# A change to a kernel

A Trainium2 kernel in Tile for eight cores. Each change is traced through the code before it is run; then its result is given, and at the end why.

## The inputs

From the reference program:

~~~python
D_MODEL = 2048
BATCH = 1
SEQ = 256
DEPTH = 1
MIX_WIDTH = D_MODEL
ATTN_WIDTH = MIX_WIDTH // 2
CONV_WIDTH = MIX_WIDTH - ATTN_WIDTH
HEAD_DIM = 128
N_HEADS = ATTN_WIDTH // HEAD_DIM
CONV_GROUP = 128
N_CONV_GROUPS = CONV_WIDTH // CONV_GROUP
CONV_K = 3
IN_WIDTH = 3 * ATTN_WIDTH + 3 * CONV_WIDTH
MOBA_BLOCK = 256
MOBA_TOPK = 3
Q_CHUNK = 32
D_FF = 5632
FFN_CONV_K = 3
EPS = 1e-6
NEG_INF = -1e30
kernel_name = "hybrid_moba_shortconv_convffn_block"
_drawn_inputs = setup_float32
def setup_float32(seed: int = 0) -> dict:
    key = jax.random.key(0)
    ks = jax.random.split(key, 20)
    f32 = jnp.float32
    nrm = lambda k, shape, s: jax.random.normal(k, shape, f32) * s
    gain = lambda k, shape: 1.0 + 0.02 * jax.random.normal(k, shape, f32)
    return {
        "x": jax.random.normal(ks[0], (BATCH, SEQ, D_MODEL), f32),
        "c": jax.random.normal(ks[1], (BATCH, D_MODEL), f32),
        "w_ada": nrm(ks[2], (DEPTH, D_MODEL, 6 * D_MODEL), 0.5 * D_MODEL ** -0.5),
        "b_ada": nrm(ks[3], (DEPTH, 6 * D_MODEL), 0.02),
        "norm1_g": gain(ks[4], (DEPTH, D_MODEL)),
        "w_in": nrm(ks[5], (DEPTH, D_MODEL, IN_WIDTH), D_MODEL ** -0.5),
        "q_norm_g": gain(ks[6], (DEPTH, HEAD_DIM)),
        "k_norm_g": gain(ks[7], (DEPTH, HEAD_DIM)),
        "conv_w": nrm(ks[8], (DEPTH, CONV_K, CONV_WIDTH), CONV_K ** -0.5),
        "conv_b": nrm(ks[9], (DEPTH, CONV_WIDTH), 0.02),
        "attn_out_g": gain(ks[10], (DEPTH, ATTN_WIDTH)),
        "conv_out_g": gain(ks[11], (DEPTH, CONV_WIDTH)),
        "w_out": nrm(ks[12], (DEPTH, MIX_WIDTH, D_MODEL), MIX_WIDTH ** -0.5),
        "norm2_g": gain(ks[13], (DEPTH, D_MODEL)),
        "w_ffn_up": nrm(ks[14], (DEPTH, D_MODEL, 2 * D_FF), D_MODEL ** -0.5),
        "ffn_conv_w": nrm(ks[15], (DEPTH, FFN_CONV_K, 2 * D_FF), FFN_CONV_K ** -0.5),
        "ffn_conv_b": nrm(ks[16], (DEPTH, 2 * D_FF), 0.02),
        "w_ffn_down": nrm(ks[17], (DEPTH, D_FF, D_MODEL), D_FF ** -0.5),
    }
def setup_float32(seed=0):
    import zlib
    import numpy as np
    out = dict(_drawn_inputs(seed))
    spreads = {}
    factors = {'norm1_g': 7.366,
     'q_norm_g': 8.0,
     'k_norm_g': 8.0,
     'conv_b': 8.0,
     'attn_out_g': 8.0,
     'conv_out_g': 8.0,
     'norm2_g': 8.0,
     'ffn_conv_b': 8.0}
    for name, (base, spread) in spreads.items():
        noise = np.random.default_rng([zlib.crc32(name.encode()), seed]).standard_normal(out[name].shape)
        drawn = base * np.exp(spread * noise) if base else spread * noise
        out[name] = __import__('jax').numpy.asarray(drawn.astype(out[name].dtype))
    for name, factor in factors.items():
        out[name] = (out[name] * factor).astype(out[name].dtype)
    return out
def setup_inputs():
    return {k: jnp.asarray(v).astype(jnp.bfloat16) for k, v in setup_float32(0).items()}
~~~

## The kernel

This version passes the check below. Parts that the changes do not touch are left out, as marked.

~~~python
from contextlib import ExitStack
import numpy as np
import concourse.bass as bass
from concourse import mybir
from concourse.masks import make_identity
MESH = ("core_a", "core_b", "hbm")
QUAD = ("core_b", "hbm")
BF = mybir.dt.bfloat16
F32 = mybir.dt.float32
F16 = mybir.dt.float16
ALU = mybir.AluOpType
ACTF = mybir.ActivationFunctionType
AX = mybir.AxisListType
ENG = mybir.EngineType
EPS = 1e-6
NEG = -1e30
IN_FLIGHT_US = 2.9
LN_SET = "natural_log_exp_and_others"
SILU_SET = "silu_and_others"
def input_shard_spec():
    return {
        "norm1_g": (None, MESH),
        "norm2_g": (None, MESH),
        "w_in": (None, None, "core_a"),
        "conv_w": (None, None, QUAD),
        "conv_b": (None, QUAD),
        "attn_out_g": (None, QUAD),
        "conv_out_g": (None, QUAD),
        "w_out": (None, None, MESH),
        "w_ffn_down": (None, MESH, None),
    }
def kernel(tc, ins, outs):
    nc = tc.nc
    pid = nc.sync.partition_id()
# ... lines 35 to 37 left out
    with ExitStack() as es:
# ... lines 39 to 41 left out
        adap = es.enter_context(tc.sbuf_pool(name="adap", bufs=2))
        bigp = es.enter_context(tc.sbuf_pool(name="bigp", bufs=1))
        xbp = es.enter_context(tc.sbuf_pool(name="xbp", bufs=4))
        psum = es.enter_context(tc.psum_pool(name="psum", bufs=7))
        psum1 = es.enter_context(tc.psum_pool(name="psum1", bufs=1))
        def ct(shape, dt, name):
            return const.tile(shape, dt, name=name)
        def ps(name, dt=F32):
            return psum.tile([128, 512 if dt == F32 else 1024], dt, name=name, tag="ps")
        mm = nc.tensor.matmul
        def ts(eng, o, i, s1, s2=0.0, op0=ALU.mult, op1=ALU.bypass):
            return eng.tensor_scalar(out=o, in0=i, scalar1=s1, scalar2=s2, op0=op0, op1=op1)
        def tt(eng, o, a, b, op):
            return eng.tensor_tensor(out=o, in0=a, in1=b, op=op)
        def stt(o, a, s, b, op0=ALU.mult, op1=ALU.mult):
            return nc.vector.scalar_tensor_tensor(out=o, in0=a, scalar=s, in1=b, op0=op0, op1=op1)
        modg = ct([128, 8, 4], F32, "modg")
        ag_mix = [ct([128, 8, 256], BF, f"ag_mix{j}") for j in range(2)]
        ag_rows = ct([8, 256], F32, "ag_rows")
        ag_x2 = [ct([128, 8, 258], BF, f"ag_x2_{j}") for j in range(2)]
        ag_rows2 = ct([8, 256], F32, "ag_rows2")
        PIECES = [(0, 0, 128), (0, 128, 128), (1, 0, 128), (1, 128, 64), (1, 192, 64)]
        rrecv = [ct([128, 8, w], BF, f"rrecv{i}") for i, (_, _, w) in enumerate(PIECES)]
        fin = [ct([128, 8, 256], BF, f"fin{t}") for t in range(2)]
        nc.scalar.preload_act_table_set(SILU_SET)
        c_sb = ct([128, 16], BF, "c_sb")
        r1 = ct([8, 256], BF, "r1")
        r2 = ct([8, 256], BF, "r2")
        r3 = ct([8, 768], BF, "r3")
        roles = ct([128, 2], F32, "roles")
# ... lines 72 to 75 left out
        nc.scalar.dma_start(out=c_sb[:], in_=ins["c"][0].rearrange("(p kt) -> p kt", p=128))
        bada = ins["b_ada"].rearrange("o (m r c) -> (o m) r c", m=6, r=8)
        nc.scalar.dma_start(out=r2[0:6, :], in_=bada[:, bass.ds(pid_a, 1), :].rearrange("m o c -> m (o c)"))
        nc.scalar.dma_start(out=r2[6:7, :], in_=ins["norm1_g"][:, :])
        nc.scalar.dma_start(out=r2[7:8, :], in_=ins["norm2_g"][:, :])
        ident = ct([128, 128], BF, "ident")
# ... lines 82 to 96 left out
        def load(o, i, us):
            d = nc.sync.dma_start(out=o, in_=i)
            total, dep = 0.0, None
            for prev, pus in reversed(bulk):
                total += pus
                if total >= IN_FLIGHT_US:
                    dep = prev
                    break
            if dep is not None and len(bulk) >= 6:
                tc.add_manual_dep(
                    d.ins, dep.ins.name,
                    mybir.DependencyInfo(mybir.DependencyClass.Sync, mybir.DependencyReason.DATA),
                    reason="bulk window")
            bulk.append((d, us))
        wad = ins["w_ada"][0].rearrange("(p kt) (m r c) -> p kt m r c", p=128, m=6, r=8)
        wada = {}
        def load_ada(m):
            w = adap.tile([128, 16, 256], BF, name=f"wada{m}", tag="wada")
            for h in range(4):
                load(w[:, h * 4:h * 4 + 4, :],
                     wad[:, h * 4:h * 4 + 4, m, bass.ds(pid, 1), :].rearrange("p k o c -> p k (o c)"), 0.8)
            wada[m] = w
        x_sb = [xbp.tile([128, 2048], BF, name=f"x_sb{t}", tag="xb") for t in range(2)]
# ... lines 120 to 123 left out
        w_in = bigp.tile([128, 16, 3, 256], BF, name="w_in", tag="big")
# ... lines 125 to 132 left out
        w_out = ct([128, 16, 256], BF, "w_out")
# ... lines 134 to 137 left out
        load_ada(2)
        load_ada(4)
        load_ada(3)
        wu = ins["w_ffn_up"][0].rearrange("(r j p) (h s c) -> p j r h s c", p=128, j=2, h=2, s=8)
        w_upA = ct([128, 16, 2, 384], BF, "w_upA")
        w_upB = ct([128, 16, 2, 320], BF, "w_upB")
        for w, c0, cw in ((w_upA, 0, 384), (w_upB, 384, 320)):
            for q in range(4):
                for h in range(2):
                    load(w[:, q * 4:q * 4 + 4, h, :],
                         wu[:, q // 2, (q % 2) * 4:(q % 2) * 4 + 4, h, bass.ds(pid, 1), c0:c0 + cw]
                         .rearrange("p r o c -> p r (o c)"), cw / 320.0)
        ident16 = ct([128, 128], F16, "ident16")
        nc.vector.tensor_copy(out=ident16[:], in_=ident[:])
        onesd = ct([128, 128], BF, "onesd")
        nc.vector.memset(onesd[:], 1.0 / 128)
        ones1 = ct([128, 1], BF, "ones1")
        nc.vector.memset(ones1[:], 1.0)
        ones8b = ct([8, 128], F32, "ones8b")
        nc.vector.memset(ones8b[:], 1.0 / 2048)
        selA = ct([8, 128], F32, "selA")
        selC = ct([8, 128], F32, "selC")
# ... lines 160 to 172 left out
        nc.gpsimd.affine_select(out=selC[:], in_=selC[:], compare_op=ALU.is_ge, fill=0.0,
                                base=-4, pattern=[[0, 128]], channel_multiplier=1)
        def rsqrt(dst, src, tmp, scale=1.0):
            nc.scalar.activation(out=tmp, in_=src, func=ACTF.Ln, bias=eps_t[0:src.shape[0]], scale=scale)
            nc.scalar.activation(out=dst, in_=tmp, func=ACTF.Exp, scale=-0.5)
        small = psum1.tile([128, 512], F32, name="small")
        silu_c = ct([128, 16], F32, "silu_c")
        silu_p = ct([128, 16, 2], BF, "silu_p")
# ... lines 181 to 186 left out
        xs = [xbp.tile([128, 2048], F16, name=f"xs{t}", tag="xb") for t in range(2)]
# ... lines 188 to 192 left out
        tp = ps("tp_par", BF)
        for j in range(2):
            nc.tensor.transpose(tp[:, 8 * j:8 + 8 * j], r2[:, j * 128:(j + 1) * 128], ident[0:8, 0:8])
        nc.vector.tensor_copy(out=par[:, 0:16], in_=tp[:, 0:16])
        p2 = par[:, 0:16].rearrange("p (j m) -> p j m", j=2)
        xT = [psum.tile([128, 4, 256], F16, name=f"xT{g}", tag="ps") for g in range(4)]
        for t in range(2):
            for kt in range(16):
                nc.tensor.transpose(xT[kt // 4][:, kt % 4, t * 128:(t + 1) * 128],
                                    xs[t][:, kt * 128:(kt + 1) * 128], ident16[:])
        mods = ct([128, 12], F32, "mods")
        def gemv(m):
            for j in range(2):
                col = m * 2 + j
                for kt in range(16):
                    mm(small[:, 2 * col:2 * col + 2], lhsT=wada[m][:, kt, j * 128:(j + 1) * 128],
                       rhs=silu_p[:, kt, :], start=(kt == 0), stop=(kt == 15))
            nc.vector.tensor_reduce(out=mods[:, 2 * m:2 * m + 2],
                                    in_=small[:, 4 * m:4 * m + 4].rearrange("p (j h) -> p j h", h=2),
                                    op=ALU.add, axis=AX.X)
        msend = ct([128, 4], F32, "msend")
        mtmp = ct([128, 4], F32, "mtmp")
        gemv(1)
        tt(nc.vector, mtmp[:, 0:2], mods[:, 2:4], p2[:, :, 1], ALU.add)
        stt(msend[:, 0:2], mtmp[:, 0:2], 1.0, p2[:, :, 6], ALU.add, ALU.mult)
        gemv0b = ps("gemv0b")
        for kt in range(16):
            for j, o in ((0, small[:, 0:2]), (1, gemv0b[:, 0:2])):
                mm(o, lhsT=wada[0][:, kt, j * 128:(j + 1) * 128], rhs=silu_p[:, kt, :],
                   start=(kt == 0), stop=(kt == 15))
# ... lines 223 to 225 left out
        groups = [list(range(8))]
# ... lines 227 to 229 left out
        sems = iter(cc.sems)
        def bcast(dst, src, pat="R p f -> S p R f"):
            s = next(sems)
            n = cc.remote_dma_broadcast_einops(dst, src, remote_sem=s, repeat=pat)
            cc.wait_inc(s, n, acquire=[dst])
        bcast(modg[:], msend[:])
        nc.vector.tensor_copy(out=r3[:, 704:768], in_=r3[:, 640:704])
        for j in range(2):
            nc.tensor.transpose(tp[:, 64 + 8 * j:72 + 8 * j], r1[:, j * 128:(j + 1) * 128], ident[0:8, 0:8])
        for i in range(5):
            nc.tensor.transpose(tp[:, 80 + 8 * i:88 + 8 * i], r3[:, i * 128:(i + 1) * 128], ident[0:8, 0:8])
        nc.tensor.transpose(tp[:, 120:128], r3[:, 640:768], ident[0:8, 0:8])
        par2 = ct([128, 64], F32, "par2")
        nc.vector.tensor_copy(out=par2[:], in_=tp[:, 64:128])
        p1 = par2[:, 0:16].rearrange("p (j q) -> p j q", j=2)
        p3 = par2[:, 16:64].rearrange("p (i q) -> p i q", q=8)
        gains = ct([128, 2, 2], F32, "gains")
        for b in range(2):
            ts(nc.vector, gains[:, b, :], p1[:, :, 4 + b], roles[:, b:b + 1])
        dconv = ct([128, 2, 3, 128], BF, "dconv")
        for j in range(2):
            for k in range(3):
                ts(nc.vector, dconv[:, j, k, :], ident[:], p1[:, j, k:k + 1])
        hT = ct([128, 16, 256], F16, "hT")
        for kt in range(16):
            r, j = kt // 2, kt % 2
            src = xT[kt // 4][:, kt % 4, :]
            if kt % 2 == 0 or kt in (5,):
                ts(nc.vector, hT[:, kt, :], src, modg[:, r, j:j + 1], modg[:, r, 2 + j:3 + j], ALU.mult, ALU.add)
            else:
                nc.scalar.activation(out=hT[:, kt, :], in_=src, func=ACTF.Identity,
# ... lines 261 to 263 left out
        def at(shape, dt, name):
            return att.tile(shape, dt, name=name)
        qk = [ps(f"qk{j}") for j in range(2)]
        vps = ps("vps")
        kss = ps("kss")
        def proj(o, m, j, kts):
            for kt in kts:
                mm(o, lhsT=w_in[:, kt, m, j * 128:(j + 1) * 128], rhs=hT[:, kt, :],
                   start=(kt == 0), stop=(kt == 15))
        qsq = [at([128, 256], BF, f"qsq{j}") for j in range(2)]
        ksq = [at([128, 256], BF, f"ksq{j}") for j in range(2)]
        qg = [at([128, 256], F16, f"qg{j}") for j in range(2)]
        kn = [at([128, 256], F16, f"kn{j}") for j in range(2)]
        krs = [at([128, 256], F32, f"krs{j}") for j in range(2)]
# ... lines 278 to 280 left out
        S = [None, None]
        mx = at([128, 4], F32, "mx")
        nmx = at([128, 4], F32, "nmx")
        p_sb = [at([128, 384], BF, f"p_sb{j}") for j in range(2)]
        psumr = at([128, 4], F32, "psumr")
        rinv = at([128, 4], F32, "rinv")
        pn = [at([128, 384], BF, f"pn{j}") for j in range(2)]
        v16 = [at([128, 256], BF, f"v16{j}") for j in range(2)]
        vT = [at([128, 256], BF, f"vT{j}") for j in range(2)]
        pT_sb = [at([128, 384], BF, f"pT_sb{j}") for j in range(2)]
        cv = [at([128, 256], F32, f"cv{j}") for j in range(2)]
        cvs = krs
        msq = [at([128, 2, 256], BF, f"msq{j}") for j in range(2)]
        mix = [at([128, 256], BF, f"mix{j}") for j in range(2)]
        def scores(j):
            S[j] = s = ps(f"S{j}")
            mm(s[:, 0:128], lhsT=qg[j][:, 0:128], rhs=kn[j][:, 0:128], start=True, stop=False)
            mm(s[:, 0:128], lhsT=ident[:], rhs=mask[:], start=False, stop=True)
            mm(s[:, 128:384], lhsT=qg[j][:, 128:256], rhs=kn[j][:, 0:256], start=True, stop=False)
            mm(s[:, 256:384], lhsT=ident[:], rhs=mask[:], start=False, stop=True)
        def kstat(j):
            mm(kss[:, j * 256:(j + 1) * 256], lhsT=onesd[:], rhs=ksq[j][:], start=True, stop=True)
        def knorm(j):
            rsqrt(krs[j][:], kss[:, j * 256:(j + 1) * 256], krs[j][:])
            stt(kn[j][:], qk[j][:, 256:512], p1[:, 0, 7:8], krs[j][:])
        BLK = ((0, 128), (128, 384))
        def softmax(j):
            for b, (lo, hi) in enumerate(BLK):
                nc.vector.reduce_max(out=mx[:, 2 * j + b:2 * j + b + 1], in_=S[j][:, lo:hi], axis=AX.X)
            stt(nmx[:, 2 * j:2 * j + 2], mx[:, 2 * j:2 * j + 2], -1.0, rsqs[:, 2 * j:2 * j + 2])
            for b, (lo, hi) in enumerate(BLK):
                c = slice(2 * j + b, 2 * j + b + 1)
                nc.scalar.activation(out=p_sb[j][:, lo:hi], in_=S[j][:, lo:hi], func=ACTF.Exp, bias=nmx[:, c],
                                     scale=rsqs[:, c], accum_out=psumr[:, c])
        def pnorm(j):
            nc.vector.reciprocal(out=rinv[:, 2 * j:2 * j + 2], in_=psumr[:, 2 * j:2 * j + 2])
            for b, (lo, hi) in enumerate(BLK):
                ts(nc.vector, pn[j][:, lo:hi], p_sb[j][:, lo:hi], rinv[:, 2 * j + b:2 * j + b + 1])
        for kt in range(16):
            for j in range(2):
                mm(qk[j][:, 0:256], lhsT=w_in[:, kt, 0, j * 128:(j + 1) * 128], rhs=hT[:, kt, :],
                   start=(kt == 0), stop=(kt == 15))
        for j in range(2):
            nc.scalar.activation(out=qsq[j][:], in_=qk[j][:, 0:256], func=ACTF.Square)
            ts(nc.vector, qg[j][:], qk[j][:, 0:256], p1[:, 0, 6:7])
        proj(qk[0][:, 256:512], 1, 0, range(16))
# ... lines 327 to 330 left out
        nc.scalar.activation(out=ksq[0][:], in_=qk[0][:, 256:512], func=ACTF.Square)
        rsqrt(rsq[:], small[:, 64:68], rsq[:], 1.0 / 128)
        ts(nc.vector, rsqs[:], rsq[:], sm_scale)
        proj(qk[1][:, 256:512], 1, 1, range(8))
        kstat(0)
        knorm(0)
        proj(qk[1][:, 256:512], 1, 1, range(8, 16))
        nc.scalar.activation(out=ksq[1][:], in_=qk[1][:, 256:512], func=ACTF.Square)
        proj(vps[:, 0:256], 2, 0, range(8))
        kstat(1)
        scores(0)
        proj(vps[:, 0:256], 2, 0, range(8, 16))
        knorm(1)
        softmax(0)
        nc.scalar.copy(out=v16[0][:], in_=vps[:, 0:256])
        proj(vps[:, 256:512], 2, 1, range(8))
        scores(1)
        proj(vps[:, 256:512], 2, 1, range(8, 16))
        pnorm(0)
        tt(nc.vector, z[0][:, 2:258], v16[0][:], qk[0][:, 256:512], ALU.mult)
        vp = ps("vp", BF)
        for b in range(2):
            nc.tensor.transpose(vp[:, b * 128:(b + 1) * 128], v16[0][:, b * 128:(b + 1) * 128], ident[:])
        for i in range(3):
            nc.tensor.transpose(vp[:, 512 + i * 128:640 + i * 128], pn[0][:, i * 128:(i + 1) * 128], ident[:])
        softmax(1)
        nc.scalar.copy(out=vT[0][:], in_=vp[:, 0:256])
        nc.vector.tensor_copy(out=pT_sb[0][:], in_=vp[:, 512:896])
        cvp = ps("cvp")
        def conv3(j):
            for k in range(3):
                mm(cvp[:, j * 256:(j + 1) * 256], lhsT=dconv[:, j, k, :], rhs=z[j][:, k:k + 256],
                   start=(k == 0), stop=(k == 2))
        o_ps = ps("o_ps")
        def attn_out(j):
            o = o_ps[:, j * 256:(j + 1) * 256]
            mm(o, lhsT=vT[j][:, 0:128], rhs=pT_sb[j][:, 0:256], start=True, stop=False)
            mm(o_ps[:, j * 256 + 128:j * 256 + 256], lhsT=vT[j][:, 128:256], rhs=pT_sb[j][:, 256:384],
               start=False, stop=True)
        def conv_out(j):
            stt(cv[j][:], cvp[:, j * 256:(j + 1) * 256], p1[:, j, 3:4], qsb[j][:], ALU.add, ALU.mult)
            ts(nc.gpsimd, cvs[j][:], cv[j][:], gains[:, 1, j:j + 1])
        def mix_out(j):
            stt(mix[j][:], o_ps[:, j * 256:(j + 1) * 256], gains[:, 0, j:j + 1], cvs[j][:], ALU.mult, ALU.add)
            bcast(ag_mix[j][:], mix[j][:])
        def mix_sq(j):
            nc.scalar.activation(out=msq[j][:, 0, :], in_=o_ps[:, j * 256:(j + 1) * 256], func=ACTF.Square,
                                 scale=roles[:, 0:1])
            nc.scalar.activation(out=msq[j][:, 1, :], in_=cv[j][:], func=ACTF.Square, scale=roles[:, 1:2])
        qsb = [at([128, 256], F32, f"qsb{j}") for j in range(2)]
        nc.scalar.copy(out=qsb[0][:], in_=qk[0][:, 0:256])
        nc.scalar.copy(out=v16[1][:], in_=vps[:, 256:512])
        nc.scalar.copy(out=qsb[1][:], in_=qk[1][:, 0:256])
        conv3(0)
        attn_out(0)
        conv_out(0)
        tt(nc.vector, z[1][:, 2:258], v16[1][:], qk[1][:, 256:512], ALU.mult)
        mix_out(0)
        vp1 = ps("vp1", BF)
        for b in range(2):
            nc.tensor.transpose(vp1[:, b * 128:(b + 1) * 128], v16[1][:, b * 128:(b + 1) * 128], ident[:])
        pnorm(1)
        conv3(1)
        for i in range(3):
            nc.tensor.transpose(vp1[:, 512 + i * 128:640 + i * 128], pn[1][:, i * 128:(i + 1) * 128], ident[:])
        nc.scalar.copy(out=vT[1][:], in_=vp1[:, 0:256])
        nc.vector.tensor_copy(out=pT_sb[1][:], in_=vp1[:, 512:896])
        mix_sq(0)
        conv_out(1)
        attn_out(1)
        mix_out(1)
        mix_sq(1)
        rows = ps("rows")
        for n in range(4):
            mm(rows[0:1, 0:256], lhsT=ones1[:], rhs=msq[n // 2][:, n % 2, :], start=(n == 0), stop=(n == 3))
# ... lines 406 to 408 left out
        att_cm.__exit__(None, None, None)
        work = es.enter_context(tc.sbuf_pool(name="work", bufs=2, reuse_waits="tile"))
        mg = ct([128, 8], F32, "mg")
        gemv(2)
# ... lines 413 to 418 left out
        xo = ct([128, 2, 256], F32, "xo")
        nc.scalar.copy(out=xo[:], in_=xo_ps[:, 0:512].rearrange("p (j t) -> p j t", j=2))
        acc = [[ps(f"acc{b}{c}") for c in range(2)] for b in range(2)]
        def outproj(j):
            for b in range(2):
                for c in range(2):
                    for q in range(4):
                        r = b * 4 + q
                        mm(acc[b][c][:, 0:256], lhsT=w_out[:, j * 8 + r, c * 128:(c + 1) * 128],
                           rhs=ag_mix[j][:, r, :], start=(j == 0 and q == 0), stop=(j == 1 and q == 3))
        outproj(0)
        tot = ps("tot")
        gemv(4)
        outproj(1)
        for b, sel in ((0, selA), (1, selC)):
            mm(tot[:, b * 256:(b + 1) * 256], lhsT=sel[:], rhs=ag_rows[:], start=True, stop=True)
        rsm = ct([128, 512], F32, "rsm")
        rsqrt(rsm[:], tot[:], rsm[:])
# ... lines 437 to 440 left out
        xoA = ct([128, 2, 256], F32, "xoA")
        for c in range(2):
            ts(nc.gpsimd, xoA[:, c, :], xo[:, c, :], mg[:, 2 + c:3 + c])
        gemv(3)
        x2s = [ct([128, 258], BF, f"x2s{j}") for j in range(2)]
# ... lines 446 to 448 left out
        for c in range(2):
            ta = work.tile([128, 256], F32, name="ta")
            tb = work.tile([128, 256], F32, name="tb")
# ... lines 452 to 456 left out
            if c == 0:
                tt(nc.vector, mg[:, 4:6], mods[:, 6:8], p2[:, :, 3], ALU.add)
            nc.vector.tensor_copy(out=x2s[c][:, 256:258], in_=mg[:, 4 + c:5 + c].to_broadcast([128, 2]))
# ... lines 460 to 474 left out
        def upA(n):
            for s in n:
                for i in range(6):
                    mm(uA[i][:, 0:257], lhsT=w_upA[:, s, i % 2, (i // 2) * 128:(i // 2 + 1) * 128],
                       rhs=ag_x2[s // 8][:, s % 8, 0:257], start=(s == 0), stop=(s == 15))
# ... lines 480 to 485 left out
        nc.scalar.copy(out=rows2_sb[:], in_=rt2[0:1, 0:256])
# ... lines 487 to 506 left out
        def up_evac(u, dt, name, tag):
            y = work.tile([128, 258], dt, name=name, tag=tag, bufs=1)
            tt(nc.vector, y[:, 2:258], u[:, 0:256], rs2[:], ALU.mult)
            ts(nc.vector, y[:, 0:2], u[:, 256:257].to_broadcast([128, 2]), -1.0)
            return y
        def up_const(u, ws, b):
            cst = work.tile([128, 1], F32, name="cst", bufs=6)
            stt(cst[:], u[:, 256:257], ws, b, ALU.mult, ALU.add)
            return cst
# ... lines 516 to 521 left out
        def upB(i, half):
            if i not in uB:
                uB[i] = ps(f"uB{i}")
            for s in range(half * 8, half * 8 + 8):
                lhs = (w_mix[:, s, :, :].rearrange("p h c -> p (h c)") if i == 4 else
                       w_upB[:, s, i % 2, (i // 2) * 128:(i // 2 + 1) * 128])
                mm(uB[i][:, 0:257], lhsT=lhs, rhs=ag_x2[s // 8][:, s % 8, 0:257], start=(s == 0), stop=(s == 15))
        w_mix = xbp.tile([128, 16, 2, 64], BF, name="w_mix", tag="xb")
# ... lines 530 to 534 left out
        for q in range(3):
            uo = []
            for h in range(2):
                y, cst = yA[2 * q + h], cA[2 * q + h]
                u = work.tile([128, 256], F32, name="uo", tag=f"uo{h}")
# ... lines 540 to 544 left out
            sg = work.tile([128, 256], F32, name="sg")
# ... lines 546 to 548 left out
        def evacB(i):
            yB[i] = up_evac(uB[i], F16, f"yB{i}", f"yB{i}")
            if i < 4:
                h, q = i % 2, 3 + i // 2
                cB[i] = up_const(uB[i], wsum[:, h * 6 + q:h * 6 + q + 1], p3[:, q, 6 + h:7 + h])
            else:
                cB[i] = up_const(uB[i], wsum[:, 5:6], wsum[:, 11:12])
        def convB(i):
            o = ps(f"cB{i}")
            for k in range(3):
                mm(o[:, 0:256], lhsT=dB[:, i, k, :], rhs=yB[i][:, k:k + 256], start=(k == 0), stop=(k == 2))
            return o
        def gateB(i, og, ou):
            sg = work.tile([128, 256], F32, name="sg")
            if i < 4:
                nc.scalar.activation(out=sg[:], in_=og[:, 0:256], func=ACTF.Silu, bias=cB[i][:])
                stt(hid[3 + i // 2][:], ou[:, 0:256], cB[i + 1][:], sg[:], ALU.add, ALU.mult)
            else:
                nc.scalar.activation(out=sg[64:128], in_=og[0:64, 0:256], func=ACTF.Silu, bias=cB[i][0:64])
                stt(hid[5][:], og[64:128, 0:256], cB[i][64:128], sg[64:128], ALU.add, ALU.mult)
        w_dn = bigp.tile([128, 6, 2048], BF, name="w_dn", tag="big")
# ... lines 570 to 580 left out
        c0, c1 = convB(0), convB(1)
# ... lines 582 to 589 left out
        def down(t, p, ks):
            if (t, p) not in dn:
                dn[t, p] = ps(f"dn{t}{p}")
            o = dn[t, p][:].rearrange("q (d c) -> q d c", d=8)
            for k in ks:
                pr = 64 if k == 5 else 128
                w = w_dn[0:pr, k, :].rearrange("q (d c) -> q d c", d=8)[:, :, p * 64:(p + 1) * 64]
                mm(o, lhsT=hid[k][:, t * 128:(t + 1) * 128], rhs=w, start=(k == 0), stop=(k == 5))
        rs_tiles = [xbp.tile([128, 8, 256], BF, name=f"rsend{t}", tag="xb") for t in range(2)]
        rsend = [rs_tiles[t][:].rearrange("q d c -> q (d c)")[:, o * 8:(o + w) * 8].rearrange("q (d c) -> q d c", d=8)
                 for t, o, w in PIECES]
        def evac_down(t, p, piece, eng):
            _, o, w = PIECES[piece]
            dst = rsend[piece][:, :, p * 64 - o:p * 64 - o + 64]
            src = dn[t, p][:].rearrange("q (d c) -> q d c", d=8)
            if eng == 0:
                nc.vector.tensor_copy(out=dst, in_=src)
            else:
                nc.scalar.copy(out=dst, in_=src)
        def a2a(piece):
            s = next(sems)
            n = cc.remote_dma_broadcast_einops(rrecv[piece][:], rsend[piece], remote_sem=s,
                                               rearrange="R p S f -> S p R f")
            cc.wait_inc(s, n, acquire=[rrecv[piece][:]])
# ... lines 614 to 634 left out
        nc.scalar.copy(out=x2tok[:], in_=xt_ps[:].rearrange("p (t c) -> p t c", t=2))
# ... lines 636 to 650 left out
        def reduce_piece(i):
            t, o, w = PIECES[i]
            acc_ = ps(f"red{i}")
            for r in range(8):
                mm(acc_[:, 0:w], lhsT=ident[:], rhs=rrecv[i][:, r, :], start=(r == 0), stop=(r == 7))
            tmp = work.tile([128, 128], F32, name="rtmp")
            tt(nc.vector, tmp[:, 0:w], acc_[:, 0:w], g2b[:, o:o + w], ALU.mult)
            tt(nc.vector, fs[i][:], tmp[:, 0:w], x2tok[:, t, o:o + w], ALU.add)
            bcast(fin[t][:, :, o:o + w], fs[i][:])
        def store(t):
            nc.sync.dma_start(out=out[t * 128:(t + 1) * 128, :].rearrange("p (r c) -> p r c", r=8), in_=fin[t][:])
# ... lines 662 to 674 left out
~~~

## The check

Each version is built for the chip and then run in the instruction-level simulator with its race detector on. The run must end, and the outputs must be finite and agree with the reference within bounds. A version can fail by a data race, a semaphore race, a deadlock, NaN or inf, wrong values, a read of memory that it has not written, or a refusal by the build. The simulator fills memory that was never written with NaN and refuses most reads of bytes that still belong to an earlier tile. Tile gives a tile its slot at its first write; tiles of one tag take their slots in the order in which the code first writes them, while other ready work may be reordered; a deadlock over slots is found when the kernel is built.

## Change 1, to the kernel above

~~~diff
--- before.py
+++ after.py
@@ -63,8 +63,9 @@
         PIECES = [(0, 0, 128), (0, 128, 128), (1, 0, 128), (1, 128, 64), (1, 192, 64)]
         rrecv = [ct([128, 8, w], BF, f"rrecv{i}") for i, (_, _, w) in enumerate(PIECES)]
         fin = [ct([128, 8, 256], BF, f"fin{t}") for t in range(2)]
+        c_sb = ct([128, 16], BF, "c_sb")
+        nc.scalar.dma_start(out=c_sb[:], in_=ins["c"][0].rearrange("(p kt) -> p kt", p=128))
         nc.scalar.preload_act_table_set(SILU_SET)
-        c_sb = ct([128, 16], BF, "c_sb")
         r1 = ct([8, 256], BF, "r1")
         r2 = ct([8, 256], BF, "r2")
         r3 = ct([8, 768], BF, "r3")
@@ -73,7 +74,6 @@
         tab[:4, :, 0] = 1.0
         tab[4:, :, 1] = 1.0
         tab_d = nc.inline_tensor(tab)
-        nc.scalar.dma_start(out=c_sb[:], in_=ins["c"][0].rearrange("(p kt) -> p kt", p=128))
         bada = ins["b_ada"].rearrange("o (m r c) -> (o m) r c", m=6, r=8)
         nc.scalar.dma_start(out=r2[0:6, :], in_=bada[:, bass.ds(pid_a, 1), :].rearrange("m o c -> m (o c)"))
         nc.scalar.dma_start(out=r2[6:7, :], in_=ins["norm1_g"][:, :])
@@ -110,10 +110,14 @@
             bulk.append((d, us))
         wad = ins["w_ada"][0].rearrange("(p kt) (m r c) -> p kt m r c", p=128, m=6, r=8)
         wada = {}
-        def load_ada(m):
-            w = adap.tile([128, 16, 256], BF, name=f"wada{m}", tag="wada")
+        def load_ada(m, pool=None):
+            if pool is None:
+                w = adap.tile([128, 16, 256], BF, name=f"wada{m}", tag="wada")
+                w = [w[:, 0:8, :], w[:, 8:16, :]]
+            else:
+                w = [pool.tile([128, 8, 256], BF, name=f"wada{m}_{i}", tag="xb")[:] for i in range(2)]
             for h in range(4):
-                load(w[:, h * 4:h * 4 + 4, :],
+                load(w[h // 2][:, (h % 2) * 4:(h % 2) * 4 + 4, :],
                      wad[:, h * 4:h * 4 + 4, m, bass.ds(pid, 1), :].rearrange("p k o c -> p k (o c)"), 0.8)
             wada[m] = w
         x_sb = [xbp.tile([128, 2048], BF, name=f"x_sb{t}", tag="xb") for t in range(2)]
@@ -137,7 +141,7 @@
                 load(w_out[:, j * 8 + h * 4:j * 8 + h * 4 + 4, :], wo[:, j, h * 4:h * 4 + 4, :], 0.8)
         load_ada(2)
         load_ada(4)
-        load_ada(3)
+        load_ada(3, xbp)
         wu = ins["w_ffn_up"][0].rearrange("(r j p) (h s c) -> p j r h s c", p=128, j=2, h=2, s=8)
         w_upA = ct([128, 16, 2, 384], BF, "w_upA")
         w_upB = ct([128, 16, 2, 320], BF, "w_upB")
@@ -151,6 +155,8 @@
         nc.vector.tensor_copy(out=ident16[:], in_=ident[:])
         onesd = ct([128, 128], BF, "onesd")
         nc.vector.memset(onesd[:], 1.0 / 128)
+        warm_src = ct([128, 512], BF, "warm_src")
+        nc.vector.memset(warm_src[:], 0.0)
         ones1 = ct([128, 1], BF, "ones1")
         nc.vector.memset(ones1[:], 1.0)
         ones8b = ct([8, 128], F32, "ones8b")
@@ -195,34 +201,58 @@
             nc.tensor.transpose(tp[:, 8 * j:8 + 8 * j], r2[:, j * 128:(j + 1) * 128], ident[0:8, 0:8])
         nc.vector.tensor_copy(out=par[:, 0:16], in_=tp[:, 0:16])
         p2 = par[:, 0:16].rearrange("p (j m) -> p j m", j=2)
-        xT = [psum.tile([128, 4, 256], F16, name=f"xT{g}", tag="ps") for g in range(4)]
-        for t in range(2):
-            for kt in range(16):
-                nc.tensor.transpose(xT[kt // 4][:, kt % 4, t * 128:(t + 1) * 128],
-                                    xs[t][:, kt * 128:(kt + 1) * 128], ident16[:])
         mods = ct([128, 12], F32, "mods")
+        def ada_w(m, kt, j):
+            return wada[m][kt // 8][:, kt % 8, j * 128:(j + 1) * 128]
         def gemv(m):
             for j in range(2):
                 col = m * 2 + j
                 for kt in range(16):
-                    mm(small[:, 2 * col:2 * col + 2], lhsT=wada[m][:, kt, j * 128:(j + 1) * 128],
+                    mm(small[:, 2 * col:2 * col + 2], lhsT=ada_w(m, kt, j),
                        rhs=silu_p[:, kt, :], start=(kt == 0), stop=(kt == 15))
             nc.vector.tensor_reduce(out=mods[:, 2 * m:2 * m + 2],
                                     in_=small[:, 4 * m:4 * m + 4].rearrange("p (j h) -> p j h", h=2),
                                     op=ALU.add, axis=AX.X)
+        XB = [(0, 4), (4, 8), (8, 9), (9, 13), (13, 16)]
+        xTb = [psum.tile([128, b - a, 256], F16, name=f"xT{a}", tag="ps") for a, b in XB]
+        def xT(kt):
+            for n, (a, b) in enumerate(XB):
+                if a <= kt < b:
+                    return xTb[n][:, kt - a, :]
+        def xtrans(t):
+            for kt in range(16):
+                nc.tensor.transpose(xT(kt)[:, t * 128:(t + 1) * 128], xs[t][:, kt * 128:(kt + 1) * 128], ident16[:])
         msend = ct([128, 4], F32, "msend")
         mtmp = ct([128, 4], F32, "mtmp")
+        xtrans(0)
         gemv(1)
         tt(nc.vector, mtmp[:, 0:2], mods[:, 2:4], p2[:, :, 1], ALU.add)
         stt(msend[:, 0:2], mtmp[:, 0:2], 1.0, p2[:, :, 6], ALU.add, ALU.mult)
         gemv0b = ps("gemv0b")
-        for kt in range(16):
-            for j, o in ((0, small[:, 0:2]), (1, gemv0b[:, 0:2])):
-                mm(o, lhsT=wada[0][:, kt, j * 128:(j + 1) * 128], rhs=silu_p[:, kt, :],
-                   start=(kt == 0), stop=(kt == 15))
+        def gemv0(kts):
+            for kt in kts:
+                for j, o in ((0, small[:, 0:2]), (1, gemv0b[:, 0:2])):
+                    mm(o, lhsT=ada_w(0, kt, j), rhs=silu_p[:, kt, :], start=(kt == 0), stop=(kt == 15))
+        gemv0(range(8))
+        xtrans(1)
+        nc.vector.tensor_copy(out=r3[:, 704:768], in_=r3[:, 640:704])
+        for j in range(2):
+            nc.tensor.transpose(tp[:, 64 + 8 * j:72 + 8 * j], r1[:, j * 128:(j + 1) * 128], ident[0:8, 0:8])
+        for i in range(5):
+            nc.tensor.transpose(tp[:, 80 + 8 * i:88 + 8 * i], r3[:, i * 128:(i + 1) * 128], ident[0:8, 0:8])
+        nc.tensor.transpose(tp[:, 120:128], r3[:, 640:768], ident[0:8, 0:8])
+        par2 = ct([128, 64], F32, "par2")
+        nc.vector.tensor_copy(out=par2[:], in_=tp[:, 64:128])
+        p1 = par2[:, 0:16].rearrange("p (j q) -> p j q", j=2)
+        p3 = par2[:, 16:64].rearrange("p (i q) -> p i q", q=8)
+        gemv0(range(8, 16))
         for j, o in ((0, small[:, 0:2]), (1, gemv0b[:, 0:2])):
             nc.vector.tensor_reduce(out=mods[:, j:j + 1], in_=o, op=ALU.add, axis=AX.X)
         tt(nc.vector, msend[:, 2:4], mods[:, 0:2], p2[:, :, 0], ALU.add)
+        def warm(n):
+            w = ps("warm")
+            for _ in range(n):
+                mm(w[:], lhsT=onesd[:], rhs=warm_src[:], start=True, stop=True)
         groups = [list(range(8))]
         shared = [modg, *ag_mix, ag_rows, *ag_x2, ag_rows2, *rrecv, *fin]
         cc = es.enter_context(tc.collective(replica_groups=groups, shared_outs=[t[:] for t in shared],
@@ -233,43 +263,34 @@
             n = cc.remote_dma_broadcast_einops(dst, src, remote_sem=s, repeat=pat)
             cc.wait_inc(s, n, acquire=[dst])
         bcast(modg[:], msend[:])
-        nc.vector.tensor_copy(out=r3[:, 704:768], in_=r3[:, 640:704])
-        for j in range(2):
-            nc.tensor.transpose(tp[:, 64 + 8 * j:72 + 8 * j], r1[:, j * 128:(j + 1) * 128], ident[0:8, 0:8])
-        for i in range(5):
-            nc.tensor.transpose(tp[:, 80 + 8 * i:88 + 8 * i], r3[:, i * 128:(i + 1) * 128], ident[0:8, 0:8])
-        nc.tensor.transpose(tp[:, 120:128], r3[:, 640:768], ident[0:8, 0:8])
-        par2 = ct([128, 64], F32, "par2")
-        nc.vector.tensor_copy(out=par2[:], in_=tp[:, 64:128])
-        p1 = par2[:, 0:16].rearrange("p (j q) -> p j q", j=2)
-        p3 = par2[:, 16:64].rearrange("p (i q) -> p i q", q=8)
+        warm(8)
         gains = ct([128, 2, 2], F32, "gains")
         for b in range(2):
             ts(nc.vector, gains[:, b, :], p1[:, :, 4 + b], roles[:, b:b + 1])
-        dconv = ct([128, 2, 3, 128], BF, "dconv")
-        for j in range(2):
-            for k in range(3):
-                ts(nc.vector, dconv[:, j, k, :], ident[:], p1[:, j, k:k + 1])
+        gq = ct([128, 1], F32, "gq")
+        ts(nc.vector, gq[:], p1[:, 0, 6:7], roles[:, 0:1], roles[:, 1:2], ALU.mult, ALU.add)
         hT = ct([128, 16, 256], F16, "hT")
-        for kt in range(16):
+        HORDER = [0, 9, 1, 10, 2, 3, 11, 4, 12, 5, 6, 13, 7, 14, 8, 15]
+        for kt in HORDER:
             r, j = kt // 2, kt % 2
-            src = xT[kt // 4][:, kt % 4, :]
-            if kt % 2 == 0 or kt in (5,):
-                ts(nc.vector, hT[:, kt, :], src, modg[:, r, j:j + 1], modg[:, r, 2 + j:3 + j], ALU.mult, ALU.add)
+            if kt < 9:
+                ts(nc.vector, hT[:, kt, :], xT(kt), modg[:, r, j:j + 1], modg[:, r, 2 + j:3 + j], ALU.mult, ALU.add)
             else:
-                nc.scalar.activation(out=hT[:, kt, :], in_=src, func=ACTF.Identity,
+                nc.scalar.activation(out=hT[:, kt, :], in_=xT(kt), func=ACTF.Identity,
                                      scale=modg[:, r, j:j + 1], bias=modg[:, r, 2 + j:3 + j])
         att_cm = tc.sbuf_pool(name="att", bufs=1)
         att = att_cm.__enter__()
         def at(shape, dt, name):
             return att.tile(shape, dt, name=name)
-        qk = [ps(f"qk{j}") for j in range(2)]
-        vps = ps("vps")
+        qb = [ps(f"q{j}") for j in range(2)]
+        kb = [ps(f"k{j}") for j in range(2)]
+        vb = [ps(f"v{j}") for j in range(2)]
         kss = ps("kss")
         def proj(o, m, j, kts):
-            for kt in kts:
-                mm(o, lhsT=w_in[:, kt, m, j * 128:(j + 1) * 128], rhs=hT[:, kt, :],
-                   start=(kt == 0), stop=(kt == 15))
+            for n in kts:
+                kt = HORDER[n]
+                mm(o[:, 0:256], lhsT=w_in[:, kt, m, j * 128:(j + 1) * 128], rhs=hT[:, kt, :],
+                   start=(n == 0), stop=(n == 15))
         qsq = [at([128, 256], BF, f"qsq{j}") for j in range(2)]
         ksq = [at([128, 256], BF, f"ksq{j}") for j in range(2)]
         qg = [at([128, 256], F16, f"qg{j}") for j in range(2)]
@@ -292,6 +313,9 @@
         cvs = krs
         msq = [at([128, 2, 256], BF, f"msq{j}") for j in range(2)]
         mix = [at([128, 256], BF, f"mix{j}") for j in range(2)]
+        dconv = at([128, 2, 3, 128], BF, "dconv")
+        BLK = ((0, 128), (128, 384))
+        vp, cvp, ob = {}, {}, {}
         def scores(j):
             S[j] = s = ps(f"S{j}")
             mm(s[:, 0:128], lhsT=qg[j][:, 0:128], rhs=kn[j][:, 0:128], start=True, stop=False)
@@ -300,116 +324,126 @@
             mm(s[:, 256:384], lhsT=ident[:], rhs=mask[:], start=False, stop=True)
         def kstat(j):
             mm(kss[:, j * 256:(j + 1) * 256], lhsT=onesd[:], rhs=ksq[j][:], start=True, stop=True)
-        def knorm(j):
+        def knorm_act(j):
             rsqrt(krs[j][:], kss[:, j * 256:(j + 1) * 256], krs[j][:])
-            stt(kn[j][:], qk[j][:, 256:512], p1[:, 0, 7:8], krs[j][:])
-        BLK = ((0, 128), (128, 384))
-        def softmax(j):
+        def knorm_dve(j):
+            stt(kn[j][:], kb[j][:, 0:256], p1[:, 0, 7:8], krs[j][:])
+        def smax(j):
             for b, (lo, hi) in enumerate(BLK):
                 nc.vector.reduce_max(out=mx[:, 2 * j + b:2 * j + b + 1], in_=S[j][:, lo:hi], axis=AX.X)
             stt(nmx[:, 2 * j:2 * j + 2], mx[:, 2 * j:2 * j + 2], -1.0, rsqs[:, 2 * j:2 * j + 2])
+        def sexp(j):
             for b, (lo, hi) in enumerate(BLK):
                 c = slice(2 * j + b, 2 * j + b + 1)
                 nc.scalar.activation(out=p_sb[j][:, lo:hi], in_=S[j][:, lo:hi], func=ACTF.Exp, bias=nmx[:, c],
                                      scale=rsqs[:, c], accum_out=psumr[:, c])
         def pnorm(j):
-            nc.vector.reciprocal(out=rinv[:, 2 * j:2 * j + 2], in_=psumr[:, 2 * j:2 * j + 2])
             for b, (lo, hi) in enumerate(BLK):
-                ts(nc.vector, pn[j][:, lo:hi], p_sb[j][:, lo:hi], rinv[:, 2 * j + b:2 * j + b + 1])
-        for kt in range(16):
+                c = slice(2 * j + b, 2 * j + b + 1)
+                nc.vector.reciprocal(out=rinv[:, c], in_=psumr[:, c])
+                ts(nc.vector, pn[j][:, lo:hi], p_sb[j][:, lo:hi], rinv[:, c])
+        def zmul(j):
+            tt(nc.vector, z[j][:, 2:258], vb[j][:, 0:256], kb[j][:, 0:256], ALU.mult)
+        def vtrans(j):
+            vp[j] = ps(f"vp{j}", BF)
+            for b in range(2):
+                nc.tensor.transpose(vp[j][:, b * 128:(b + 1) * 128], v16[j][:, b * 128:(b + 1) * 128], ident[:])
+        def ptrans(j):
+            for i in range(3):
+                nc.tensor.transpose(vp[j][:, 512 + i * 128:640 + i * 128], pn[j][:, i * 128:(i + 1) * 128], ident[:])
+        def conv3(j):
+            cvp[j] = ps(f"cvp{j}")
+            for k in range(3):
+                mm(cvp[j][:, 0:256], lhsT=dconv[:, j, k, :], rhs=z[j][:, k:k + 256], start=(k == 0), stop=(k == 2))
+        def attn_out(j):
+            ob[j] = ps(f"o{j}")
+            mm(ob[j][:, 0:256], lhsT=vT[j][:, 0:128], rhs=pT_sb[j][:, 0:256], start=True, stop=False)
+            mm(ob[j][:, 128:256], lhsT=vT[j][:, 128:256], rhs=pT_sb[j][:, 256:384], start=False, stop=True)
+        def conv_out(j):
+            stt(cv[j][:], cvp[j][:, 0:256], p1[:, j, 3:4], qg[j][:], ALU.add, ALU.mult)
+        def conv_gain(j):
+            nc.scalar.activation(out=cvs[j][:], in_=cv[j][:], func=ACTF.Identity, scale=gains[:, 1, j:j + 1])
+        def mix_out(j):
+            stt(mix[j][:], ob[j][:, 0:256], gains[:, 0, j:j + 1], cvs[j][:], ALU.mult, ALU.add)
+            bcast(ag_mix[j][:], mix[j][:])
+        def sq_conv(j):
+            nc.scalar.activation(out=msq[j][:, 1, :], in_=cv[j][:], func=ACTF.Square, scale=roles[:, 1:2])
+        def sq_attn(j):
+            nc.scalar.activation(out=msq[j][:, 0, :], in_=ob[j][:, 0:256], func=ACTF.Square, scale=roles[:, 0:1])
+        for n in range(16):
             for j in range(2):
-                mm(qk[j][:, 0:256], lhsT=w_in[:, kt, 0, j * 128:(j + 1) * 128], rhs=hT[:, kt, :],
-                   start=(kt == 0), stop=(kt == 15))
-        for j in range(2):
-            nc.scalar.activation(out=qsq[j][:], in_=qk[j][:, 0:256], func=ACTF.Square)
-            ts(nc.vector, qg[j][:], qk[j][:, 0:256], p1[:, 0, 6:7])
-        proj(qk[0][:, 256:512], 1, 0, range(16))
+                proj(qb[j], 0, j, (n,))
+        for j in range(2):
+            nc.scalar.activation(out=qsq[j][:], in_=qb[j][:, 0:256], func=ACTF.Square)
+            ts(nc.vector, qg[j][:], qb[j][:, 0:256], gq[:])
+        for j in range(2):
+            for k in range(3):
+                ts(nc.vector, dconv[:, j, k, :], ident[:], p1[:, j, k:k + 1])
+        proj(kb[0], 1, 0, range(16))
         for j in range(2):
             for b in range(2):
                 mm(small[:, 64 + 2 * j + b:65 + 2 * j + b], lhsT=qsq[j][:, b * 128:(b + 1) * 128], rhs=ones1[:],
                    start=True, stop=True)
-        nc.scalar.activation(out=ksq[0][:], in_=qk[0][:, 256:512], func=ACTF.Square)
+        nc.scalar.activation(out=ksq[0][:], in_=kb[0][:, 0:256], func=ACTF.Square)
         rsqrt(rsq[:], small[:, 64:68], rsq[:], 1.0 / 128)
         ts(nc.vector, rsqs[:], rsq[:], sm_scale)
-        proj(qk[1][:, 256:512], 1, 1, range(8))
+        proj(kb[1], 1, 1, range(6))
         kstat(0)
-        knorm(0)
-        proj(qk[1][:, 256:512], 1, 1, range(8, 16))
-        nc.scalar.activation(out=ksq[1][:], in_=qk[1][:, 256:512], func=ACTF.Square)
-        proj(vps[:, 0:256], 2, 0, range(8))
+        knorm_act(0)
+        knorm_dve(0)
+        proj(kb[1], 1, 1, range(6, 16))
+        nc.scalar.activation(out=ksq[1][:], in_=kb[1][:, 0:256], func=ACTF.Square)
+        proj(vb[0], 2, 0, range(6))
         kstat(1)
         scores(0)
-        proj(vps[:, 0:256], 2, 0, range(8, 16))
-        knorm(1)
-        softmax(0)
-        nc.scalar.copy(out=v16[0][:], in_=vps[:, 0:256])
-        proj(vps[:, 256:512], 2, 1, range(8))
+        knorm_act(1)
+        smax(0)
+        knorm_dve(1)
+        sexp(0)
+        proj(vb[0], 2, 0, range(6, 16))
+        nc.scalar.copy(out=v16[0][:], in_=vb[0][:, 0:256])
+        zmul(0)
+        proj(vb[1], 2, 1, range(6))
         scores(1)
-        proj(vps[:, 256:512], 2, 1, range(8, 16))
+        smax(1)
         pnorm(0)
-        tt(nc.vector, z[0][:, 2:258], v16[0][:], qk[0][:, 256:512], ALU.mult)
-        vp = ps("vp", BF)
-        for b in range(2):
-            nc.tensor.transpose(vp[:, b * 128:(b + 1) * 128], v16[0][:, b * 128:(b + 1) * 128], ident[:])
-        for i in range(3):
-            nc.tensor.transpose(vp[:, 512 + i * 128:640 + i * 128], pn[0][:, i * 128:(i + 1) * 128], ident[:])
-        softmax(1)
-        nc.scalar.copy(out=vT[0][:], in_=vp[:, 0:256])
-        nc.vector.tensor_copy(out=pT_sb[0][:], in_=vp[:, 512:896])
-        cvp = ps("cvp")
-        def conv3(j):
-            for k in range(3):
-                mm(cvp[:, j * 256:(j + 1) * 256], lhsT=dconv[:, j, k, :], rhs=z[j][:, k:k + 256],
-                   start=(k == 0), stop=(k == 2))
-        o_ps = ps("o_ps")
-        def attn_out(j):
-            o = o_ps[:, j * 256:(j + 1) * 256]
-            mm(o, lhsT=vT[j][:, 0:128], rhs=pT_sb[j][:, 0:256], start=True, stop=False)
-            mm(o_ps[:, j * 256 + 128:j * 256 + 256], lhsT=vT[j][:, 128:256], rhs=pT_sb[j][:, 256:384],
-               start=False, stop=True)
-        def conv_out(j):
-            stt(cv[j][:], cvp[:, j * 256:(j + 1) * 256], p1[:, j, 3:4], qsb[j][:], ALU.add, ALU.mult)
-            ts(nc.gpsimd, cvs[j][:], cv[j][:], gains[:, 1, j:j + 1])
-        def mix_out(j):
-            stt(mix[j][:], o_ps[:, j * 256:(j + 1) * 256], gains[:, 0, j:j + 1], cvs[j][:], ALU.mult, ALU.add)
-            bcast(ag_mix[j][:], mix[j][:])
-        def mix_sq(j):
-            nc.scalar.activation(out=msq[j][:, 0, :], in_=o_ps[:, j * 256:(j + 1) * 256], func=ACTF.Square,
-                                 scale=roles[:, 0:1])
-            nc.scalar.activation(out=msq[j][:, 1, :], in_=cv[j][:], func=ACTF.Square, scale=roles[:, 1:2])
-        qsb = [at([128, 256], F32, f"qsb{j}") for j in range(2)]
-        nc.scalar.copy(out=qsb[0][:], in_=qk[0][:, 0:256])
-        nc.scalar.copy(out=v16[1][:], in_=vps[:, 256:512])
-        nc.scalar.copy(out=qsb[1][:], in_=qk[1][:, 0:256])
+        vtrans(0)
+        proj(vb[1], 2, 1, range(6, 16))
+        nc.scalar.copy(out=vT[0][:], in_=vp[0][:, 0:256])
+        sexp(1)
+        ptrans(0)
+        nc.vector.tensor_copy(out=pT_sb[0][:], in_=vp[0][:, 512:896])
         conv3(0)
+        zmul(1)
+        nc.scalar.copy(out=v16[1][:], in_=vb[1][:, 0:256])
         attn_out(0)
         conv_out(0)
-        tt(nc.vector, z[1][:, 2:258], v16[1][:], qk[1][:, 256:512], ALU.mult)
+        conv3(1)
+        conv_gain(0)
+        vtrans(1)
+        pnorm(1)
+        ptrans(1)
+        nc.scalar.copy(out=vT[1][:], in_=vp[1][:, 0:256])
+        conv_out(1)
+        conv_gain(1)
+        nc.vector.tensor_copy(out=pT_sb[1][:], in_=vp[1][:, 512:896])
         mix_out(0)
-        vp1 = ps("vp1", BF)
-        for b in range(2):
-            nc.tensor.transpose(vp1[:, b * 128:(b + 1) * 128], v16[1][:, b * 128:(b + 1) * 128], ident[:])
-        pnorm(1)
-        conv3(1)
-        for i in range(3):
-            nc.tensor.transpose(vp1[:, 512 + i * 128:640 + i * 128], pn[1][:, i * 128:(i + 1) * 128], ident[:])
-        nc.scalar.copy(out=vT[1][:], in_=vp1[:, 0:256])
-        nc.vector.tensor_copy(out=pT_sb[1][:], in_=vp1[:, 512:896])
-        mix_sq(0)
-        conv_out(1)
         attn_out(1)
         mix_out(1)
-        mix_sq(1)
+        sq_conv(0)
+        sq_conv(1)
+        sq_attn(0)
+        sq_attn(1)
+        gemv(2)
         rows = ps("rows")
-        for n in range(4):
-            mm(rows[0:1, 0:256], lhsT=ones1[:], rhs=msq[n // 2][:, n % 2, :], start=(n == 0), stop=(n == 3))
+        for n, (j, b) in enumerate(((0, 1), (1, 1), (0, 0), (1, 0))):
+            mm(rows[0:1, 0:256], lhsT=ones1[:], rhs=msq[j][:, b, :], start=(n == 0), stop=(n == 3))
         rows_sb = ct([1, 256], F32, "rows_sb")
         nc.vector.tensor_copy(out=rows_sb[:], in_=rows[0:1, 0:256])
         bcast(ag_rows[:], rows_sb[:], pat="R p f -> S (R p) f")
         att_cm.__exit__(None, None, None)
         work = es.enter_context(tc.sbuf_pool(name="work", bufs=2, reuse_waits="tile"))
         mg = ct([128, 8], F32, "mg")
-        gemv(2)
         tt(nc.vector, mg[:, 0:2], mods[:, 4:6], p2[:, :, 2], ALU.add)
         xo_ps = ps("xo_ps", BF)
         for j in range(2):
@@ -418,34 +452,39 @@
                                     x_own[:, t, j * 128:(j + 1) * 128], ident[:])
         xo = ct([128, 2, 256], F32, "xo")
         nc.scalar.copy(out=xo[:], in_=xo_ps[:, 0:512].rearrange("p (j t) -> p j t", j=2))
-        acc = [[ps(f"acc{b}{c}") for c in range(2)] for b in range(2)]
-        def outproj(j):
-            for b in range(2):
-                for c in range(2):
-                    for q in range(4):
-                        r = b * 4 + q
-                        mm(acc[b][c][:, 0:256], lhsT=w_out[:, j * 8 + r, c * 128:(c + 1) * 128],
-                           rhs=ag_mix[j][:, r, :], start=(j == 0 and q == 0), stop=(j == 1 and q == 3))
-        outproj(0)
-        tot = ps("tot")
         gemv(4)
-        outproj(1)
-        for b, sel in ((0, selA), (1, selC)):
-            mm(tot[:, b * 256:(b + 1) * 256], lhsT=sel[:], rhs=ag_rows[:], start=True, stop=True)
-        rsm = ct([128, 512], F32, "rsm")
-        rsqrt(rsm[:], tot[:], rsm[:])
         tt(nc.vector, mtmp[:, 2:4], mods[:, 8:10], p2[:, :, 4], ALU.add)
         stt(mg[:, 2:4], mtmp[:, 2:4], 1.0, p2[:, :, 7], ALU.add, ALU.mult)
         gA = ct([128, 2], F32, "gA")
         tt(nc.vector, gA[:], mg[:, 0:2], mg[:, 2:4], ALU.mult)
         xoA = ct([128, 2, 256], F32, "xoA")
         for c in range(2):
-            ts(nc.gpsimd, xoA[:, c, :], xo[:, c, :], mg[:, 2 + c:3 + c])
+            nc.scalar.activation(out=xoA[:, c, :], in_=xo[:, c, :], func=ACTF.Identity, scale=mg[:, 2 + c:3 + c])
+        acc = [[ps(f"acc{b}{c}") for c in range(2)] for b in range(2)]
+        def outproj(j, c):
+            for b in range(2):
+                for q in range(4):
+                    r = b * 4 + q
+                    mm(acc[b][c][:, 0:256], lhsT=w_out[:, j * 8 + r, c * 128:(c + 1) * 128],
+                       rhs=ag_mix[j][:, r, :], start=(j == 0 and q == 0), stop=(j == 1 and q == 3))
+        outproj(0, 0)
+        outproj(0, 1)
         gemv(3)
+        outproj(1, 0)
+        tot = ps("tot")
+        for b, sel in ((0, selA), (1, selC)):
+            mm(tot[:, b * 256:(b + 1) * 256], lhsT=sel[:], rhs=ag_rows[:], start=True, stop=True)
+        rsm = ct([128, 512], F32, "rsm")
+        rsqrt(rsm[:], tot[:], rsm[:])
+        outproj(1, 1)
         x2s = [ct([128, 258], BF, f"x2s{j}") for j in range(2)]
         x2 = ct([128, 2, 256], F32, "x2")
         x2sq = ct([128, 2, 256], BF, "x2sq")
         us = []
+        tt(nc.vector, mg[:, 4:6], mods[:, 6:8], p2[:, :, 3], ALU.add)
+        for c in range(2):
+            nc.vector.tensor_copy(out=x2s[c][:, 256:258], in_=mg[:, 4 + c:5 + c].to_broadcast([128, 2]))
+        warm(10)
         for c in range(2):
             ta = work.tile([128, 256], F32, name="ta")
             tb = work.tile([128, 256], F32, name="tb")
@@ -454,9 +493,6 @@
             tt(nc.vector, ta[:], ta[:], tb[:], ALU.add)
             us.append(ta)
             stt(x2s[c][:, 0:256], ta[:], gA[:, c:c + 1], xoA[:, c, :], ALU.mult, ALU.add)
-            if c == 0:
-                tt(nc.vector, mg[:, 4:6], mods[:, 6:8], p2[:, :, 3], ALU.add)
-            nc.vector.tensor_copy(out=x2s[c][:, 256:258], in_=mg[:, 4 + c:5 + c].to_broadcast([128, 2]))
             bcast(ag_x2[c][:], x2s[c][:])
         for c in range(2):
             stt(x2[:, c, :], us[c][:], mg[:, c:c + 1], xo[:, c, :], ALU.mult, ALU.add)
~~~

### Trace

1. The hunks in order.
 - The `c_sb` tile and its DMA move ahead of `preload_act_table_set`.
 - `load_ada(m, pool=None)` keeps wada as a list of two halves. With a pool it takes two `[128, 8, 256]` BF tiles of tag "xb".
 - `load_ada(3, xbp)` moves wada3 from tag "wada" to tag "xb".
 - `warm_src` is a new constant.
 - xT becomes five PSUM tiles under `XB`, gemv0 is split, the `tp` transposes and `par2` move up, and `warm(8)` is added.
 - `gq`, `HORDER`, and separate `qb`/`kb`/`vb` banks replace `qk`/`vps`. `dconv` moves to the att pool.
 - The attention helpers are split. `qsb` is dropped, `zmul` reads PSUM, and `conv_gain` goes to ScalarE.
 - gemv(2), gemv(4), `xoA`, `outproj(j, c)`, `tot`, the mg[:, 4:6] write and `warm(10)` are reordered or added.

2. First hunk. `c_sb` is allocated and loaded by the same ACT queue, still before its reader `silu_c`. The source and destination are unchanged. It closes on `nc.scalar.dma_start(out=c_sb[:], ...)`.

3. Indices of `load_ada`. For h = 0, 1, 2, 3 the target is w[0] rows 0:4, w[0] rows 4:8, w[1] rows 0:4, w[1] rows 4:8, with source kt 0:4, 4:8, 8:12, 12:16. `ada_w` reads `wada[m][kt // 8][:, kt % 8, ...]`: kt 0 gives half 0 row 0, kt 9 gives half 1 row 1, kt 15 gives half 1 row 7. The indices match. Each xb tile is 8*256*2 = 4096 bytes per partition, equal to x_sb's 2048*2, so the slot size does not grow.

4. Slots of tag "xb". The pool line is `xbp = ... bufs=4` and the diff does not touch it. First writes in code order are x_sb0 and x_sb1 (loads, in the part left out just after their declaration), then wada3_0 and wada3_1 (`load_ada(3, xbp)`), then xs0 and xs1, declared later at `xs = [xbp.tile(...)]`. Before the change xs0 and xs1 took slots 3 and 4. Now wada3_0 and wada3_1 take them, and xs0 is the fifth tile. Question: which of the first four is freed before xs0 is written?

5. x_sb0 and x_sb1. The lines that fill xs are left out. By shape and name, xs is the F16 form of the two `[128, 2048]` BF tiles x_sb, and no other printed tile of that shape exists before the transposes read xs. A plain sync DMA could not fill it, since the input is BF and the Trainium skill's DMA page ties a casting DMA to GpSimd. So x_sb[t] has its reader in the instruction that writes xs[t], and it cannot be released before xs[t] holds a slot. On that reading xs0 cannot take slot 1 or 2.

6. wada3_0 and wada3_1. Their only reader is `gemv(3)`, printed after `outproj(0, 1)`. By data alone gemv(3) needs only wada3 and `silu_p`, so a scheduler free to reorder ready work might run it early and free the slots. What else must it follow? It writes `small[:, 12:16]`, and `small` is one PSUM tile in one bank. Earlier in code ScalarE reads that bank: `rsqrt(rsq[:], small[:, 64:68], rsq[:], 1.0 / 128)`. Same-bank accesses by two engines within a tensor are serialized in code order, so the matmuls of gemv(3) must wait for that read, although the columns differ. The Trainium skill's PSUM page explains why: a TensorE write and a ScalarE read collide by bank and quadrant, not by address.

7. Following that read back. `small[:, 64:68]` comes from `qsq`, which is Square of `qb[j]`; `qb` comes from `proj` over `hT`; `hT` reads `xT(kt)`; and `xT(kt)` is the transpose of `xs[t]`. The ring is therefore: xs0 waits for a slot; slots 3 and 4 wait for gemv(3); gemv(3) waits for the read of `small`; that read waits for xs. Slots 1 and 2 wait for the writer of xs itself. No member can move first. The cycle does not depend on timing, because tiles of one tag are first written in code order.

8. Could wada3 be loaded after xs instead? Its loads are issued in code before w_upA's and long before xs, so the tag order puts it ahead. The "wada" slots do not help: wada2 and wada4 need only the releases of gemv(1) and gemv0, which depend on `silu_p`. The wada3 loads therefore can run and take the slots. The finding stands.

9. PSUM tag "ps", 7 slots. tp, five xTb and gemv0b make 7. warm is the eighth and takes tp's slot, since `par2` is now copied before it. q0 takes gemv0b's slot and q1 warm's; k0 onward follow the hT reads of xTb. At S0 the q banks are free after qsq and qg. vp0 follows k0, k1, kss, v0, S0, v1, S1 and takes kss after `knorm_act(1)`. Later, xo_ps, four acc, tot and warm fit in seven. No ring here.

10. XB shapes. The widest tile is 4*256*2 = 2048 bytes, one bank. kt 8 lies alone in its tile, so VectorE (kt < 9) and ScalarE (kt >= 9) read disjoint banks. HORDER holds each of 0 to 15 once. `start=(n == 0)` falls on kt 0 and `stop` on kt 15, for every core.

11. gemv0 split. Group j=0 stays open in `small` over `xtrans(1)` and the `tp` transposes. These write other banks, so no `first_mm` clears its bits, and gemv(1) finishes before the group opens.

12. `gq` = gain*roles0 + roles1, that is the gain on attention cores and 1 on conv cores. `conv_out` then gates with raw q in F16 where the conv branch counts. The unused branch is multiplied by a zero in `gains` and stays finite through the max-subtracted Exp. Both pointer scalars are F32.

13. `zmul`: `tt(nc.vector, z[j][:, 2:258], vb[j][:, 0:256], kb[j][:, 0:256], ALU.mult)`. Both inputs are PSUM; before, v16 was in SBUF. The Trainium skill's PSUM page says a VectorE instruction may take at most one tensor input from PSUM and that a second is read as zeros with no error. z would then be zero and the conv half wrong on the chip. This is a second fault. Whether the builder refuses it is not settled by any printed line.

14. The remainder. `rows` sums the four msq parts in a new order, each written before it. mg[:, 4:6] is written before the two copies into x2s[:, 256:258]. `warm` writes a bank that nobody reads, from written `onesd` and `warm_src`. `xoA` moves to ScalarE with operands in SBUF.

15. Ranking. The slot ring on tag "xb" is found when the kernel is built, before any simulated value exists. Its weak point is the unseen lines that fill xs. The two-PSUM product in `zmul` would give wrong values if the build went through, or a refusal if the builder checks it. The forecast is a deadlock: five tiles of tag "xb" are wanted on four slots before any can be released.

Verdict before the run: it deadlocks (chance of passing: 5 in 100).

### Result

The version was refused by the build.

~~~text
AssertionError: tensor_tensor: in0 and in1 cannot both be in PSUM; an instruction reads at most one non-scalar input from PSUM (copy one to SBUF first)
~~~

## Trying a fix

Step 13 found it: in `zmul`, `in0` is `vb[j]` and `in1` is `kb[j]`, the two PSUM inputs that the assertion names. `v16[j]` supplies the SBUF input, once its copy precedes `zmul(1)`. The ring of steps 4 to 7 also needs `load_ada(3, xbp)` behind the xs writes.

~~~diff
--- before.py
+++ after.py
@@ -142,5 +142,4 @@
         load_ada(2)
         load_ada(4)
-        load_ada(3, xbp)
         wu = ins["w_ffn_up"][0].rearrange("(r j p) (h s c) -> p j r h s c", p=128, j=2, h=2, s=8)
         w_upA = ct([128, 16, 2, 384], BF, "w_upA")
@@ -202,4 +201,5 @@
         nc.vector.tensor_copy(out=par[:, 0:16], in_=tp[:, 0:16])
         p2 = par[:, 0:16].rearrange("p (j m) -> p j m", j=2)
+        load_ada(3, xbp)
         mods = ct([128, 12], F32, "mods")
         def ada_w(m, kt, j):
@@ -344,5 +344,5 @@
                 ts(nc.vector, pn[j][:, lo:hi], p_sb[j][:, lo:hi], rinv[:, c])
         def zmul(j):
-            tt(nc.vector, z[j][:, 2:258], vb[j][:, 0:256], kb[j][:, 0:256], ALU.mult)
+            tt(nc.vector, z[j][:, 2:258], v16[j][:], kb[j][:, 0:256], ALU.mult)
         def vtrans(j):
             vp[j] = ps(f"vp{j}", BF)
@@ -415,6 +415,6 @@
         nc.vector.tensor_copy(out=pT_sb[0][:], in_=vp[0][:, 512:896])
         conv3(0)
+        nc.scalar.copy(out=v16[1][:], in_=vb[1][:, 0:256])
         zmul(1)
-        nc.scalar.copy(out=v16[1][:], in_=vb[1][:, 0:256])
         attn_out(0)
         conv_out(0)
~~~

`zmul` reads one PSUM tensor, and both `v16` copies precede it. In tag xb the x_sb and xs tiles now fill the four slots; the wada3 halves likely follow x_sb0 and x_sb1, whose last readers should be the left-out xs writes. No SBUF is added by the repair. Remaining risks are a left-out late reader of x_sb, the new load order in the bulk window, and faults that the early refusal hid. Chance of passing: 77 in 100.

The patched version passed the check.

The run confirms that the patched version passes; it was not run on a chip. The `zmul` part cures the fault, and gives up issuing `zmul(1)` ahead of the `v16[1]` copy. No run reached the ring, so "also needs" is not proven: it guesses at the left-out xs lines. No run tested the moved `load_ada(3, xbp)` alone. That move gives up issuing the wada3 loads before those of `w_upA` and `w_upB`.

## Why change 1 failed

The rule comes from the message, and the Trainium skill's PSUM page agrees: a VectorE instruction takes at most one tensor input from PSUM. Before the change, the product read `v16[0][:]` or `v16[1][:]`, SBUF copies in the `att` pool, against `qk[j][:, 256:512]` in PSUM. One input lay in each memory, and that protected it.

On a chip. The build refuses this version, so no program exists and nothing reaches a chip.

The trace in hindsight. Step 13 found the pair and the rule, then left the refusal open, and step 15 ranked it second. Step 15 put the slot ring first because it is "found when the kernel is built". It did not ask which build check comes earlier. The assertion stops the call that creates the instruction; slots are scheduled after all instructions have been issued. So an illegal operand that the call itself refuses is refused before any slot deadlock can be found. The check also listed, among the ways to fail, a refusal by the build. The printed operands were enough to see the illegal pair, though no line printed before the result says that the build refuses it.

The ring of steps 4 to 8 was never run: the assertion came before it, and the lines that fill `xs` are left out. The patched version passed with both the operand and the place of `load_ada(3, xbp)` changed, so its pass does not show that the old place would have deadlocked.

Step 8 also went too far in saying that the wada3 loads "can run". Through `add_manual_dep`, `load` makes the first wada3 load wait for the first wada4 load, because four loads of 0.8 reach `IN_FLIGHT_US`. Step 8 itself makes the wada2 and wada4 slots wait for gemv(1) and gemv0. Yet gemv0 depends on more than `silu_p`: it writes `gemv0b`, whose first write follows those of the `xTb` tiles of tag "ps", and the transposes that write these read `xs`. That wait would be a second way into a ring, not a way out of the first.

To carry over. When a change makes a VectorE instruction with two tensor inputs read a matmul result directly instead of its SBUF copy, check that the other tensor input is not in PSUM too. Rank such an operand refusal ahead of a slot deadlock, which is found only once all instructions have been issued.
